# A change to a kernel

A Trainium2 kernel in raw Bass. Each change is traced through the code before it is run; then its result is given, and at the end why.

## The inputs

From the reference program:

~~~python
D_MODEL = 1024
BATCH = 1
SEQ = 512
DEPTH = 1
N_HEADS = 16
N_KV_HEADS = 2
GROUP = N_HEADS // N_KV_HEADS
HEAD_DIM = 64
WINDOW = 128
BLOCK = 128
ATTN_SCALE = 1.0 / math.sqrt(HEAD_DIM)
NEG_INF = -1e30
POOL_WINDOWS = (2, 4, 8, 16)
N_POOL_GROUPS = len(POOL_WINDOWS)
POOL_GROUP = 128
POOL_W = N_POOL_GROUPS * POOL_GROUP
Q_W = N_HEADS * HEAD_DIM
KV_W = N_KV_HEADS * HEAD_DIM
IN_W = Q_W + 2 * KV_W + POOL_W + 2 * D_MODEL
SPLITS = (Q_W, Q_W + KV_W, Q_W + 2 * KV_W, Q_W + 2 * KV_W + POOL_W, Q_W + 2 * KV_W + POOL_W + D_MODEL)
PEER_HEADS = 8
N_KEYS = 128
N_EXPERTS = N_KEYS * N_KEYS
D_KEY = 256
D_HALF = D_KEY // 2
PEER_TOPK = 16
PEER_CHUNK = 128
EPS = 1e-5
MIX_WIDTH = D_MODEL
ATTN_WIDTH = MIX_WIDTH // 2
ATTN_HEADS = ATTN_WIDTH // HEAD_DIM
SGU_WIDTH = MIX_WIDTH - ATTN_WIDTH
SGU_GROUP_DIM = 64
SGU_GROUPS = SGU_WIDTH // SGU_GROUP_DIM
SGU_CHUNK = 128
DILATED_PATTERNS = ((128, 1), (512, 4), (2048, 16))
BLOCK_Q = 128
ROPE_THETA = 500000.0
def setup_inputs(seed=0):
    out = dict(first_inputs(seed))
    for name, value in second_inputs(seed + 1).items():
        if name != "x":
            out[name + "_2"] = value
    return out
def setup_inputs(seed=0):
    import zlib
    import numpy as np
    out = dict(_drawn_inputs(seed))
    spreads = {}
    factors = {'attn_sinks': 5.386, 'sgu_ln_gain_2': 6.123, 'sgu_ln_bias_2': 33.727}
    for name, (base, spread) in spreads.items():
        noise = np.random.default_rng([zlib.crc32(name.encode()), seed]).standard_normal(out[name].shape)
        drawn = base * np.exp(spread * noise) if base else spread * noise
        out[name] = __import__('jax').numpy.asarray(drawn.astype(out[name].dtype))
    for name, factor in factors.items():
        out[name] = (out[name] * factor).astype(out[name].dtype)
    return out
~~~

## The kernel

This version passes the check below. Parts that the changes do not touch are left out, as marked.

~~~python
from contextlib import ExitStack
import numpy as np
import concourse.bass as bass
from concourse import mybir
BF16, F32, F32R, I32, U32 = mybir.dt.bfloat16, mybir.dt.float32, mybir.dt.float32r, mybir.dt.int32, mybir.dt.uint32
ALU, ACT, AX = mybir.AluOpType, mybir.ActivationFunctionType, mybir.AxisListType
P = 128
SEQ, D = 512, 1024
TILES = SEQ // P
CHUNKS = D // P
ITEM = 2048
RAW, SPLIT = 3, 3
HEADS, KV_HEADS, DH = 16, 2, 64
Q_W, KV_W, POOL_W = HEADS * DH, KV_HEADS * DH, 512
WINDOWS = (2, 4, 8, 16)
PAD = 16
EPS1 = 1e-5
SCALE = DH ** -0.5
MASKED = -1e30
PHEADS, KEYS, TOPK = 8, 128, 16
# ... lines 21 to 23 left out
J = 4
# ... lines 25 to 30 left out
HEADS2, W2 = 8, 512
EPS2, LN_EPS = 1e-6, 1e-5
ROT_HALF = 8
FF = 2816
FF_CHUNKS = FF // P
FF_PARTS = (12, 10)
def value_order():
    late, spilled = list(range(EARLY, GROUPS)), list(range(SPILLED))
    order = list(range(SPILLED, EARLY))
    while late or spilled:
        if late:
            order.append(late.pop(0))
        if spilled and len(spilled) >= len(late):
# ... lines 44 to 50 stand in the diff
        ("g_post_ffn", 1024)]
def spans(table):
    at, out = 0, {}
    for name, width in table:
# ... lines 55 to 57 left out
class Engine:
    def __init__(self, sem):
        self.sem, self.count, self.waited, self.steps = sem, 0, {}, []
    def do(self, build, *after, tell=True):
        waits = []
        for sem, value in after:
            if self.waited.get(id(sem), 0) < value:
                self.waited[id(sem)] = value
                waits.append((sem, value))
        self.steps.append((waits, build, tell))
        if tell:
            self.count += 1
            return (self.sem, self.count)
    def start_dma(self, build, sem, total, *after):
        self.do(lambda: build().then_inc(sem, 16), *after, tell=False)
        return (sem, total)
    def run(self, eng):
        for waits, build, tell in self.steps:
# ... lines 76 to 80 left out
class Slot:
    def __init__(self, ap):
        self.ap, self.free = ap, ()
# ... lines 84 to 89 stand in the diff
def build(nc, t, out):
    col, n_col = spans(COLUMNS)
    tab, n_tab = spans(TABLES)
    row, n_row = spans(ROWS)
    with ExitStack() as ctx:
# ... lines 95 to 97 left out
        top = [base]
        def fixed(name, shape, dt=F32):
            size = int(np.prod(shape)) * 4
            tensor = nc.alloc_sbuf_tensor_at(name, [P] + shape, dt, offset=top[0])
            top[0] += -(-size // 32) * 32
            return tensor
        columns = fixed("columns", [n_col])
        tables = fixed("tables", [n_tab])
        v_sink_rows = fixed("v_sink_rows", [144])
# ... lines 107 to 113 stand in the diff
        area_size = nc.sbuf_usable_end - area
        def place(name, at, shape, dt=F32):
            assert at % 32 == 0 and at + int(np.prod(shape)) * 4 <= area_size, (name, area_size)
            return nc.alloc_sbuf_tensor_at(name, [P] + shape, dt, offset=area + at)
        def column(name, c=None):
            s = col[name]
            return columns[:, s] if c is None else columns[:, s.start + c:s.start + c + 1]
        def table(name):
# ... lines 122 to 127 stand in the diff
            return pe.do(lambda: T.matmul(o, l, r, start=start, stop=stop), *after, tell=tell)
        def mm3(o, l, r, start, stop, *after, tell=False):
            mm(o, l[0], r[0], start, False, *after)
            mm(o, l[0], r[1], False, False)
            return mm(o, l[1], r[0], False, stop, tell=tell)
        def turn(o, i, *after, tell=False):
            return pe.do(lambda: T.transpose(o, i, ident), *after, tell=tell)
        def activation(o, i, f, *after, **kw):
            return act.do(lambda: A.activation(o, i, f, **kw), *after)
        def tt_op(eng, builder, o, a, b, op, *after):
            return eng.do(lambda: builder.tensor_tensor(o, a, b, op), *after)
        def vv(o, a, b, op, *after):
            return tt_op(dve, V, o, a, b, op, *after)
        def vs(o, a, s1, op0, *after, s2=None, op1=ALU.bypass):
            return dve.do(lambda: V.tensor_scalar(o, a, s1, s2, op0, op1), *after)
        def stt(o, a, s, b, op0, op1, *after):
            return dve.do(lambda: V.scalar_tensor_tensor(out=o, in0=a, scalar=s, in1=b, op0=op0, op1=op1), *after)
        def split(high, low, x, *after, low_on=None):
            h = activation(high, x, ACT.Copy, *after)
            eng, builder = low_on or (pool, G)
            return h, tt_op(eng, builder, low, x, high.bitcast(F32), ALU.subtract, h, *after)
        small_sem, x_sem = sem("small_loaded"), [sem(f"x_loaded_{n}") for n in range(TILES)]
        for n in range(TILES):
            src = t["x"][n * P:(n + 1) * P, :]
            sp.start_dma(lambda n=n, src=src: S.dma_start(resid[:, n, :], src), x_sem[n], 16)
        smalls = [(columns[:, :], t["columns"]), (tables[:, :], t["tables"]),
                  (v_sink_rows[:, :], t["rows"][0:1, 0:144].to_broadcast([P, 144]))]
        for dst, src in smalls:
            act.start_dma(lambda dst=dst, src=src: A.dma_start(dst, src), small_sem, 0)
        small = (small_sem, 16 * len(smalls))
        x_in = [(x_sem[n], 16) for n in range(TILES)]
        b_v_row, sink_row = v_sink_rows[:, 0:128], v_sink_rows[:, 128:144]
        items = []
# ... lines 161 to 165 left out
        def load_item(n):
# ... lines 167 to 170 left out
            sp.start_dma(lambda: S.dma_start(raw_items[r][:, 0:width], items[n]), raw_sem[r], 0, *raw_free[r])
        def split_item(n):
# ... lines 173 to 176 left out
            there = (raw_sem[r], 16 * (n // RAW + 1))
# ... lines 178 to 209 left out
        for at, g in enumerate(ORDER):
            items += v_items(g)
            if at + AHEAD < GROUPS and ORDER[at + AHEAD] >= EARLY:
                items += u_items(ORDER[at + AHEAD])
# ... lines 214 to 232 stand in the diff
            chunks = [4] * (k_items - 1) + [k_last]
            def products(bank, kk, tile, w, there):
                for c in range(chunks[kk]):
                    first, last = kk == 0 and c == 0, kk == k_items - 1 and c == chunks[kk] - 1
# ... lines 237 to 250 left out
            out_banks = [banks.next() for _ in range(TILES)]
            for kk in range(k_items):
                n, w, there = take()
                dones = [products(out_banks[tile], kk, tile, w, there) for tile in range(TILES)]
# ... lines 255 to 265 stand in the diff
                    if 0 <= step - k < count:
                        stages[k](step - k)
        def rms_stages(src, width, eps, srcs_ready, extra=(), on_scalar=False):
            def square(tile):
# ... lines 270 to 278 left out
                made["var"] = vs(stats[:, 4 + tile:5 + tile], stats[:, tile:tile + 1], 1.0 / width, ALU.mult, a,
                                 s2=eps, op1=ALU.add)
            def root(tile, var):
# ... lines 282 to 290 stand in the diff
            def scale(tile):
                inv = root(tile, var[tile])
                s = normed.next()
                on_way[tile] = s, activation(s.ap[:, 0:width], src(tile), ACT.Copy, inv, *s.free,
# ... lines 295 to 368 stand in the diff
                masked = stt(s.ap[:, 2 * b:2 * b + 2, 0:n],
                             bank.ap.rearrange("p (h k) -> p h k", h=2)[:, :, 0:n], SCALE, mask,
                             ALU.mult, ALU.add, done, *s.free)
# ... lines 372 to 378 stand in the diff
            x = state[u]
            s, st, n = x["s"], x["st"], x["n"]
# ... lines 381 to 385 left out
        def probabilities(u):
            x = state[u]
            s, st, n = x["s"], x["st"], x["n"]
            total, sink_e, inv = (st.ap[:, k, :] for k in (1, 2, 3))
# ... lines 390 to 395 left out
        def turn_probabilities(u):
            x = state[u]
# ... lines 398 to 404 stand in the diff
                x["c"] = activation(pt.ap[:, kb, :], bank.ap, ACT.Copy, done, *pt.free)
                bank.free = (x["c"],)
# ... lines 407 to 474 stand in the diff
            made["ya", c] = activation(ya[:, c, :], bank, ACT.Copy, done, attended)
            return made["ya", c]
        feature_major(ot, 8, ya_finish)
        ot_read = (pe.sem, pe.count)
# ... lines 479 to 488 stand in the diff
        merged = (place("merged_high", 16384, [CHUNKS, SEQ], F32R), place("merged_low", 32768, [CHUNKS, SEQ], F32R))
        gate = Ring([place(f"gate_{n}", POOL_AT + n * 2048, [SEQ])[:, :] for n in range(4)])
        for s in gate.slots:
            s.free = (*y_ready, done)
        for pair in range(4):
            a_items = take()
            halves = {}
            for kind, bias in (("a", "b_ga"), ("p", "b_gp")):
                n, w, there = a_items if kind == "a" else take()
                for e in range(2):
                    c = 2 * pair + e
                    bank = banks.next()
                    for k in range(CHUNKS):
                        done = mm3(bank.ap, tuple(h[:, k * 256 + e * P:k * 256 + (e + 1) * P] for h in w),
                                   tuple(h[:, k, :] for h in xt), k == 0, k == CHUNKS - 1, *there, *bank.free,
                                   tell=(k == CHUNKS - 1))
# ... lines 505 to 509 left out
            n, w, there = take()
            for e in range(2):
                c = 2 * pair + e
                bank = banks.next()
                for k in range(4):
                    done = mm3(bank.ap, tuple(h[:, k * 256 + e * P:k * 256 + (e + 1) * P] for h in w),
                               tuple(h[:, k, :] for h in ypt), k == 0, k == 3, *there, *y_ready, *bank.free,
                               tell=(k == 3))
# ... lines 518 to 525 left out
        x_ready = ga.free
        added = {}
        def residual_add(half):
            def finish(tile, bank, done):
                r = resid[:, tile, half * 512:(half + 1) * 512]
                added[tile] = vv(r, r, bank, ALU.add, done)
                return added[tile]
            return finish
# ... lines 534 to 540 stand in the diff
        sub_keys = place("sub_keys", 24576, [2 * PHEADS, KEYS])
        query = Ring([place(f"query_{n}", 32768 + n * 2048, [SEQ])[:, :] for n in range(2)])
        key_score = Ring([place(f"key_score_{n}", 36864 + n * 2048, [TILES, KEYS])[:, :, :] for n in range(2)])
# ... lines 544 to 576 left out
        def top16(v, i, x, *after):
            a = dve.do(lambda: V.max(v[:, 0:8], x), *after)
            dve.do(lambda: V.max_index(i[:, 0:8], v[:, 0:8], x), a)
            b = dve.do(lambda: V.match_replace(x, v[:, 0:8], x, LOWEST), (dve.sem, dve.count))
# ... lines 581 to 599 left out
        spill = nc.dram_tensor("spilled_hidden", [SPILLED, P, J * SEQ], F32, kind="Internal").ap()
# ... lines 601 to 604 left out
        def hidden_steps(g, j, ring):
# ... lines 606 to 622 left out
            if j == J - 1 and g < SPILLED:
# ... lines 624 to 626 left out
                st = act.start_dma(lambda: A.dma_start(spill[g], src), spill_sem[k], spills[k], a)
# ... lines 628 to 632 left out
        def reload_hidden(g):
# ... lines 634 to 637 left out
            there = act.start_dma(lambda: A.dma_start(dst, spill[g]), reload_sem[k], reloads[k], *slot.free,
# ... lines 639 to 643 left out
        for tile in range(TILES):
            def half(x, which):
                return x[:, tile, :, :].rearrange("p (h two) k -> p two h k", two=2)[:, which, :, :]
            a = vv(cand[:, :, :].rearrange("p h (a b) -> p h a b", a=TOPK),
                   half(top_v, 0).unsqueeze(3).to_broadcast([P, PHEADS, TOPK, TOPK]),
                   half(top_v, 1).unsqueeze(2).to_broadcast([P, PHEADS, TOPK, TOPK]), ALU.add, keys_done,
                   (dve.sem, dve.count))
# ... lines 651 to 660 left out
            for which, at, dst, f in ((0, a_f, first, fa), (1, b_f, second, fb)):
                flat = at.rearrange("p h k -> p (h k)")
                x = vv(same[:, :, :], iota_k, flat.unsqueeze(2).to_broadcast([P, PAIRS, TOPK]), ALU.is_equal, f,
                       as_float, (dve.sem, dve.count))
# ... lines 665 to 675 left out
            for k, src in enumerate((first, second, gate_w)):
                done = turn(bank.ap[:, k * P:(k + 1) * P], src.rearrange("p h k -> p (h k)"), looked, y, *bank.free,
                            tell=(k == 2))
# ... lines 679 to 682 left out
        chosen = (dve.sem, dve.count)
        gates = nc.dram_tensor("expert_gates", [GATE_CHUNKS, KEYS, KEYS, GATE_T], F32, kind="Internal").ap()
        staged = Ring([place(f"staged_{n}", 24576 + n * 16384, [KEYS, GATE_T])[:, :, :] for n in range(2)])
        hot_i, hot_high, hot_low = (
            Ring([place(f"{name}_{n}", 57344 + (at + n) * 2048, [4, KEYS], F32R)[:, :, :] for n in range(depth)])
            for name, at, depth in (("hot_i", 0, 4), ("hot_j_high", 4, 3), ("hot_j_low", 7, 3)))
        stored_sem = [sem(f"gates_stored_{n}") for n in range(2)]
# ... lines 690 to 697 stand in the diff
                return
            tok = 4 * quad
# ... lines 700 to 723 left out
        steps, between = early_steps(), len(early) * CHUNKS
# ... lines 725 to 755 left out
        gates_built = (pe.sem, pe.count)
# ... lines 757 to 763 left out
        def load_gates(at):
# ... lines 765 to 769 left out
            gate_there[g] = (s, act.start_dma(lambda: A.dma_start(s.ap, src), gate_sem[at % 2], 16 * (at // 2 + 1),
# ... lines 771 to 815 left out
        experts_done = (pe.sem, pe.count)
        row_sem = [sem(f"row_loaded_{n}") for n in range(4)]
        def load_row(name, first, last, at, k, *after):
            width = row[last].stop - row[first].start
            dst = place(name, at, [width])
            src = t["rows"][0:1, row[first].start:row[last].stop].to_broadcast([P, width])
            return dst, act.start_dma(lambda: A.dma_start(dst[:, :], src), row_sem[k], 16, *after)
# ... lines 823 to 825 left out
        var = {}
        def final_square(tile):
            square(tile)
            var[tile] = made["var"]
        def final_scale(tile):
# ... lines 831 to 837 stand in the diff
        pos_i = place("pos_i", 65536, [TILES], I32)
        pos_f = place("pos_f", 65568, [TILES])
# ... lines 840 to 850 left out
        masks_in = act.start_dma(lambda: A.dma_start(times_never[:, :], t["dilated_masks"]), masks_sem, 16, *x_ready)
# ... lines 852 to 863 left out
        for part in (part1, part2, part3):
# ... lines 865 to 877 left out
        u_gate = place("u_gate", 24576, [TILES, W2])
# ... lines 879 to 897 left out
        for tile in range(TILES):
# ... lines 899 to 903 left out
            after = (made["qk", 0, tile], made["qk", 1, tile], rope_ready, (dve.sem, dve.count))
# ... lines 905 to 908 left out
        for which, dst in ((0, q2t), (1, k2t)):
# ... lines 910 to 921 left out
        projected = (pe.sem, pe.count)
# ... lines 923 to 925 left out
        o2 = place("o2", 0, [TILES, W2])
# ... lines 927 to 929 left out
        def scores2(u):
            tile, c = units2[u]
            n = (tile + 1) * P
# ... lines 933 to 939 stand in the diff
            state[u] = dict(s=score2.next(), st=stat2.next(), n=n, banks=two)
        def maximum2(u):
# ... lines 942 to 949 left out
        def exponents2(u):
            x = state[u]
            s, n = x["s"], x["n"]
            for par in range(2):
                x["e"] = activation(s.ap[:, par, 0:n], s.ap[:, par, 0:n], ACT.Exp, x["m"],
                                    bias=x["st"].ap[:, 0, par:par + 1])
# ... lines 956 to 964 left out
        def turn_probabilities2(u):
            x = state[u]
# ... lines 967 to 973 stand in the diff
                x["c"] = activation(pt.ap[:, par, 0:n], bank.ap[:, 0:n], ACT.Copy, done, *pt.free)
                bank.free = (x["c"],)
            s.free = (done,)
# ... lines 977 to 983 stand in the diff
                    done = mm(bank.ap[:, par * DH:(par + 1) * DH], x["pt"].ap[:, par, kb * P:(kb + 1) * P],
                              v2[:, kb, head * DH:(head + 1) * DH], kb == 0, kb == tile, x["c"],
# ... lines 986 to 991 left out
            made["o2", tile] = o
# ... lines 993 to 1012 left out
        def gain(tile):
            v = v_gate[:, tile, :]
            b = stt(v, v, stats[:, 8 + tile:9 + tile], ln_rows[:, 0:W2], ALU.mult, ALU.mult, made["deviation"],
# ... lines 1016 to 1022 stand in the diff
            made["gated"] = stt(u, bank.ap[:, 0:256].rearrange("p (n f) -> p n f", n=TILES), column("b_spatial", g), u,
                                ALU.add, ALU.mult, done, *(made[id(u_gate), k] for k in range(TILES)))
            bank.free = (made["gated"],)
        gating = [lambda: centre(0), lambda: centre(1), lambda: centre(2), lambda: centre(3), deviation,
# ... lines 1027 to 1039 stand in the diff
        x_ready = made["normed"]
        y2 = place("y2", 0, [TILES, D])
        turned_all = (pe.sem, pe.count)
        g_pm, g_pm_in = load_row("g_post_mix_row", "g_post_mix", "g_post_mix", 61440, 2, attended2, attended2_d,
                                 turned_all)
        def y_finish(half):
            def finish(tile, bank, done):
# ... lines 1047 to 1051 left out
        out_done = (pe.sem, pe.count)
# ... lines 1053 to 1055 left out
        def add_stages(y, gain, gain_in, srcs_ready):
            square, root = rms_stages(y, D, EPS2, srcs_ready, on_scalar=True)
            var = {}
            def stats_of(tile):
                square(tile)
                var[tile] = made["var"]
            def add(tile):
                added[tile] = add_normed(y(tile), gain, gain_in, tile, root(tile, var[tile]))
# ... lines 1064 to 1070 stand in the diff
        down = place("down", 49152, [TILES, D])
        act_g = Ring([place(f"act_g_{n}", 65536 + n * 2048, [SEQ])[:, :] for n in range(4)])
        normed_done = (*x_ready, (pe.sem, pe.count), (dve.sem, dve.count))
# ... lines 1074 to 1077 left out
        for part, chunks in enumerate(FF_PARTS):
            for pair in range(chunks // 2):
                silu = []
                for kind in range(2):
                    n, w, there = take()
# ... lines 1083 to 1116 left out
            ff_free = ((pe.sem, pe.count),)
            x_ready = keep_x
        out_sem = sem("out_stored")
        down_in = dict(added)
        def store(tile):
            sp.start_dma(lambda: S.dma_start(out[tile * P:(tile + 1) * P, :], resid[:, tile, :]), out_sem, 0,
                         added[tile])
        in_turn(add_stages(lambda n: down[:, n, :], g_pf, g_pf_in, lambda n: (down_in[n],)) + [store])
        sp.do(None, (out_sem, 16 * TILES), *all_stored, *(made["spilled", g] for g in range(SPILLED)), tell=False)
# ... lines 1126 to 1128 left out
        def _(e):
            sp.run(e)
        @block.scalar
        def _(e):
            act.run(e)
        @block.vector
        def _(e):
            dve.run(e)
        @block.gpsimd
        def _(e):
            pool.run(e)
# ... lines 1140 to 1146 stand in the diff
    out = []
    for c in range(c0, c1, 512):
# ... lines 1149 to 1152 left out
def lay_out(i):
    w_in = i["w_in"][0]
    k0, v0 = Q_W, Q_W + KV_W
# ... lines 1156 to 1167 stand in the diff
    items += row_items(i["w_o"][0], 0, D)
    items += column_items(i["w_query"][0], 0, 2048)
# ... lines 1170 to 1172 left out
    gate, up = column_items(i["w_gate_2"][0], 0, FF), column_items(i["w_up_2"][0], 0, FF)
    at = 0
    for chunks in FF_PARTS:
# ... lines 1176 to 1180 left out
    for n, x in enumerate(items):
        weights[n, :, :x.shape[1]] = x
# ... lines 1183 to 1190 stand in the diff
    rows = [b[v0:p0], i["attn_sinks"][0], i["ln_final_g"], i["post_mix_norm_2"][0], i["sgu_ln_gain_2"][0],
            i["sgu_ln_bias_2"][0], i["post_ffn_norm_2"][0]]
# ... lines 1193 to 1212 left out
    count = np.minimum(np.arange(1, PAD + 1)[None, :], np.array(WINDOWS)[:, None]).astype(np.float32)
    freq = np.float32(500000.0) ** (-np.arange(0, 16, 2, dtype=np.float32) / np.float32(16))
    every = lambda r: np.broadcast_to(np.asarray(r, np.float32).reshape(1, -1), (P, np.size(r)))
    parts = [np.eye(P), every(np.arange(P)), every(np.arange(TOPK)), np.where(near, 0.0, MASKED), every(1 / count),
             every(freq)]
    masks = [times, np.where(times > 0, 0.0, MASKED)]
    return tuple(np.ascontiguousarray(np.concatenate(x, axis=1).astype(np.float32)) for x in (parts, masks))
# ... lines 1220 to 1231 left out
~~~

## The check

Each version is built for the chip and then run in the instruction-level simulator with its race detector on. The run must end, and the outputs must be finite and agree with the reference within bounds. A version can fail by a data race, a semaphore race, a deadlock, NaN or inf, wrong values, a read of memory that it has not written, or a refusal by the build. The simulator fills memory that was never written with NaN and refuses most reads of bytes that still belong to an earlier tile.

## Change 1, to the kernel above

~~~diff
--- before.py
+++ after.py
@@ -44,7 +44,7 @@
             order.append(spilled.pop(0))
     return order
 ORDER = value_order()
-COLUMNS = [("b_q", 8), ("b_k", 2), ("b_pool", 4), ("b_ga", 8), ("b_gp", 8), ("g_mix", 8), ("g_ffn", 8),
+COLUMNS = [("b_q", 8), ("b_k", 1), ("b_pool", 4), ("b_ga", 8), ("b_gp", 8), ("g_mix", 8), ("g_ffn", 8),
            ("pool_scale", 4), ("g_pre_mix", 8), ("g_out", 8), ("g_pre_ffn", 8), ("b_spatial", 8)]
 TABLES = [("ident", 128), ("iota", 128), ("iota_k", 16), ("window_mask", 256), ("inv_count", 64), ("inv_freq", 8)]
 ROWS = [("b_v", 128), ("sinks", 16), ("g_final", 1024), ("g_post_mix", 1024), ("ln_gain", 512), ("ln_bias", 512),
@@ -84,6 +84,10 @@
 class Ring:
     def __init__(self, aps):
         self.slots, self.n = [Slot(a) for a in aps], 0
+    def part(self, first, last):
+        ring = Ring([])
+        ring.slots = self.slots[first:last]
+        return ring
     def next(self):
         self.n += 1
         return self.slots[(self.n - 1) % len(self.slots)]
@@ -107,7 +111,10 @@
         neg_sinks = fixed("neg_sinks", [HEADS])
         stats = fixed("stats", [16])
         resid = fixed("resid", [TILES, D])
-        xt = (fixed("xt_high", [CHUNKS, SEQ], F32R), fixed("xt_low", [CHUNKS, SEQ], F32R))
+        xt_low_at = top[0]
+        xt_low, xt_high = fixed("xt_low", [CHUNKS, SEQ], F32R), fixed("xt_high", [CHUNKS, SEQ], F32R)
+        xt = (xt_high, xt_low)
+        xt_gained = nc.alloc_sbuf_tensor_at("xt_gained", [P, CHUNKS, SEQ], F32, offset=xt_low_at)
         raw_items = [fixed(f"raw_{n}", [ITEM]) for n in range(RAW)]
         split_items = [(fixed(f"high_{n}", [ITEM], F32R), fixed(f"low_{n}", [ITEM], F32R)) for n in range(SPLIT)]
         area = top[0]
@@ -122,6 +129,7 @@
             return tables[:, tab[name]]
         ident = table("ident")
         banks = Ring([ctx.enter_context(nc.psum_tensor(f"bank_{n}", [P, 512], F32))[:, :] for n in range(8)])
+        attn_banks, fill_banks = banks.part(0, 6), banks.part(6, 8)
         pe, act, dve, pool, sp = (Engine(sem(n)) for n in ("pe_done", "act_done", "dve_done", "pool_done", "sp_done"))
         V, A, T, G, S = nc.vector, nc.scalar, nc.tensor, nc.gpsimd, nc.sync
         def mm(o, l, r, start, stop, *after, tell=False):
@@ -214,19 +222,25 @@
         for n in range(peer_at, n_w):
             items.append(w_all[n])
         start_stream()
-        def feature_major(x, chunks, finish):
+        def feature_major(*args):
+            for _ in feature_steps(*args, banks):
+                pass
+        def feature_steps(x, chunks, finish, ring):
             for pair in range(chunks // 2):
                 n, w, there = take()
                 k = x_chunks(x)
                 for e in range(2):
-                    bank = banks.next()
+                    bank = ring.next()
                     for c in range(k):
                         done = mm3(bank.ap, tuple(h[:, c * 256 + e * P:c * 256 + (e + 1) * P] for h in w),
                                    tuple(h[:, c, :] for h in x), c == 0, c == k - 1,
                                    *there, *bank.free, *(x_ready if c == 0 else ()), tell=(c == k - 1))
+                        if c < k - 1:
+                            yield
                     if e == 1:
                         give_back(n, done)
                     bank.free = (finish(2 * pair + e, bank.ap, done),)
+                    yield
         def x_chunks(x):
             return x[0].shape[1]
         def token_major(x, k_items, finish, k_last=4, by_tile=False):
@@ -255,11 +269,10 @@
                 give_back(n, dones[-1])
             for tile, bank in enumerate(out_banks):
                 bank.free = (finish(tile, bank.ap, dones[tile]),)
-        NORM_AT = area_size // 32 * 32 - 16384
+        NORM_AT = area_size // 32 * 32 - 12288
         normed = Ring([place(f"normed_{n}", NORM_AT + n * 4096, [D])[:, :] for n in range(2)])
-        squared = Ring([place(f"squared_{n}", NORM_AT + 12288 + n * 2048, [D // 2]).bitcast(BF16)[:, :]
+        squared = Ring([place(f"squared_{n}", NORM_AT + 8192 + n * 2048, [D // 2]).bitcast(BF16)[:, :]
                         for n in range(2)])
-        gained = Ring([place(f"gained_{n}", NORM_AT + 8192 + n * 2048, [4, P])[:, :, :] for n in range(2)])
         def in_turn(stages, count=TILES):
             for step in range(count + len(stages) - 1):
                 for k in reversed(range(len(stages))):
@@ -282,9 +295,9 @@
                 b = activation(stats[:, 4 + tile:5 + tile], stats[:, 4 + tile:5 + tile], ACT.Sqrt, var)
                 return dve.do(lambda: V.reciprocal(stats[:, 8 + tile:9 + tile], stats[:, 4 + tile:5 + tile]), b)
             return square, root
-        def norm_stages(src, width, eps, gain, dst, chunk0, srcs_ready, dst_free=(), extra=()):
+        def norm_stages(src, width, eps, gain, chunk0, srcs_ready, dst_free=(), extra=()):
             square, root = rms_stages(src, width, eps, srcs_ready, extra)
-            var, on_way = {}, {}
+            var, on_way, gained = {}, {}, {}
             def stats_of(tile):
                 square(tile)
                 var[tile] = made["var"]
@@ -295,74 +308,78 @@
                                              scale=stats[:, 8 + tile:9 + tile])
             def turned(tile):
                 s, n = on_way[tile]
+                gained[tile] = []
                 for half in range(width // 512):
                     bank = banks.next()
                     for c in range(4):
                         f = (half * 4 + c) * P
                         done = turn(bank.ap[:, c * P:(c + 1) * P], s.ap[:, f:f + P], n, *bank.free, small,
                                     tell=(c == 3))
-                    g = gained.next()
                     c0 = col[gain].start + chunk0 + half * 4
-                    scaled = vv(g.ap, bank.ap.rearrange("p (c t) -> p c t", c=4),
-                                columns[:, c0:c0 + 4].unsqueeze(2).to_broadcast([P, 4, P]), ALU.mult,
-                                done, *g.free)
-                    bank.free = (scaled,)
                     where = (slice(None), slice(chunk0 + half * 4, chunk0 + half * 4 + 4),
                              slice(tile * P, (tile + 1) * P))
-                    g.free = split(dst[0][where], dst[1][where], g.ap, scaled, *dst_free)
+                    scaled = vv(xt_gained[where], bank.ap.rearrange("p (c t) -> p c t", c=4),
+                                columns[:, c0:c0 + 4].unsqueeze(2).to_broadcast([P, 4, P]), ALU.mult, done, *dst_free)
+                    bank.free = (scaled,)
+                    gained[tile].append((where, scaled))
                 s.free = (done,)
-                made["normed"] = g.free
-            return [stats_of, scale, turned]
+            def halves(tile):
+                for where, scaled in gained[tile]:
+                    made["normed"] = made["normed", tile] = split(xt_high[where], xt_low[where],
+                                                                  xt_gained[where], scaled)
+            return [stats_of, scale, turned, halves]
         made = {}
-        in_turn(norm_stages(lambda n: resid[:, n, :], D, EPS1, "g_mix", xt, 0, lambda n: (x_in[n],)))
+        in_turn(norm_stages(lambda n: resid[:, n, :], D, EPS1, "g_mix", 0, lambda n: (x_in[n],)))
         x_ready = made["normed"]
         ns = vs(neg_sinks[:, :], sink_row, -1.0, ALU.mult, small)
         qt = place("qt", 0, [CHUNKS, SEQ])
         ot = (place("ot_high", 16384, [CHUNKS, SEQ], F32R), place("ot_low", 32768, [CHUNKS, SEQ], F32R))
-        kt = place("kt", 49152, [KV_HEADS, SEQ])
+        kt = place("kt", 49152, [SEQ])
         v_tok = place("v_tok", 53248, [TILES, KV_W])
         score = Ring([place(f"score_{n}", 55296 + n * 4096, [4, 256])[:, :, :] for n in range(3)])
         prob_t = Ring([place(f"prob_t_{n}", 67584 + n * 4096, [2, 512])[:, :, :] for n in range(2)])
         head_stat = Ring([place(f"head_stat_{n}", 75776 + n * 128, [5, 4])[:, :, :] for n in range(4)])
-        o_tmp = Ring([place(f"o_tmp_{n}", 76288 + n * 2048, [4, P])[:, :, :] for n in range(2)])
+        padded = [place(f"padded_{n}", 76288 + n * 2112, [PAD + SEQ]) for n in range(4)]
         def q_finish(c, bank, done):
             made["q", c] = activation(qt[:, c, :], bank, ACT.Identity, done, bias=column("b_q", c))
             return made["q", c]
-        def k_finish(c, bank, done):
-            made["k", c] = activation(kt[:, c, :], bank, ACT.Identity, done, bias=column("b_k", c))
-            return made["k", c]
         feature_major(xt, 8, q_finish)
-        feature_major(xt, 2, k_finish)
         n, w, there = take()
+        bank = banks.next()
+        for c in range(CHUNKS):
+            done = mm3(bank.ap, tuple(h[:, c * P:(c + 1) * P] for h in w), tuple(h[:, c, :] for h in xt), c == 0,
+                       c == CHUNKS - 1, *there, *bank.free, tell=(c == CHUNKS - 1))
+        k_made = activation(kt[:, :], bank.ap, ACT.Identity, done, bias=column("b_k"))
+        bank.free = (k_made,)
         bank = banks.next()
         for tile in range(TILES):
             for c in range(CHUNKS):
                 done = mm3(bank.ap[:, tile * P:(tile + 1) * P], tuple(h[:, c, tile * P:(tile + 1) * P] for h in xt),
-                           tuple(h[:, c * P:(c + 1) * P] for h in w), c == 0, c == CHUNKS - 1, *there, *bank.free,
+                           tuple(h[:, (8 + c) * P:(9 + c) * P] for h in w), c == 0, c == CHUNKS - 1, *bank.free,
                            tell=(c == CHUNKS - 1))
         give_back(n, done)
         v_made = vv(v_tok[:, :, :], bank.ap.rearrange("p (n f) -> p n f", n=TILES),
                     b_v_row.unsqueeze(1).to_broadcast([P, TILES, KV_W]), ALU.add, done)
         bank.free = (v_made,)
-        units = [(blk, g, par) for blk in range(TILES) for g in range(KV_HEADS) for par in range(2)]
+        units = [(blk, g, four) for blk in range(TILES) for g in range(KV_HEADS) for four in range(2)]
         state = {}
         def scores(u):
-            blk, g, par = units[u]
-            rows = slice(par * DH, (par + 1) * DH)
+            blk, g, four = units[u]
+            rows = slice(g * DH, (g + 1) * DH)
             keys = slice(max(blk - 1, 0) * P, (blk + 1) * P)
             n = keys.stop - keys.start
             pair_banks = []
             for b in range(2):
-                bank = banks.next()
+                bank = attn_banks.next()
                 for e in range(2):
-                    c = 4 * g + 2 * b + e
-                    done = mm(bank.ap[:, e * 256:e * 256 + n], qt[rows, c, blk * P:(blk + 1) * P], kt[rows, g, keys],
-                              True, True, *bank.free, made["q", c], made["k", g], tell=(e == 1))
+                    c = 4 * four + 2 * b + e
+                    done = mm(bank.ap[:, e * 256:e * 256 + n], qt[rows, c, blk * P:(blk + 1) * P], kt[rows, keys],
+                              True, True, *bank.free, made["q", c], k_made, tell=(e == 1))
                 pair_banks.append((bank, done))
             state[u] = dict(s=score.next(), st=head_stat.next(), n=n, banks=pair_banks)
         def maximum(u):
             x = state[u]
-            blk, g, par = units[u]
+            blk, g, four = units[u]
             s, st, n = x["s"], x["st"], x["n"]
             mask = table("window_mask")[:, 256 - n:256].unsqueeze(1).to_broadcast([P, 2, n])
             for b, (bank, done) in enumerate(x["banks"]):
@@ -372,7 +389,7 @@
                 bank.free = (masked,)
             neg_max, sink_e = st.ap[:, 0, :], st.ap[:, 2, :]
             m = dve.do(lambda: V.tensor_reduce(neg_max, s.ap[:, :, 0:n], AX.X, ALU.max, negate=True), masked, *st.free)
-            own = slice(8 * g + par, 8 * g + 8, 2)
+            own = slice(8 * g + 4 * four, 8 * g + 4 * four + 4)
             x["m"] = vv(neg_max, neg_max, neg_sinks[:, own], ALU.min, m, ns)
             x["d"] = vv(sink_e, neg_max, sink_row[:, own], ALU.add, x["m"])
         def exponents(u):
@@ -398,7 +415,7 @@
             s, n = x["s"], x["n"]
             pt = x["pt"] = prob_t.next()
             for kb in range(n // P):
-                bank = banks.next()
+                bank = attn_banks.next()
                 for h in range(4):
                     done = turn(bank.ap[:, h * P:(h + 1) * P], s.ap[:, h, kb * P:(kb + 1) * P], x["p"], *bank.free,
                                 tell=(h == 3))
@@ -407,68 +424,73 @@
             s.free = (done,)
         def values(u):
             x = state.pop(u)
-            blk, g, par = units[u]
-            rows = slice(par * DH, (par + 1) * DH)
+            blk, g, four = units[u]
+            rows = slice(g * DH, (g + 1) * DH)
             nb = x["n"] // P
-            bank = banks.next()
+            bank = attn_banks.next()
             for kb in range(nb):
                 done = mm(bank.ap[rows, :], v_tok[:, blk - nb + 1 + kb, g * DH:(g + 1) * DH], x["pt"].ap[:, kb, :],
                           kb == 0, kb == nb - 1, x["c"], v_made, *bank.free, tell=(kb == nb - 1))
             x["pt"].free = (done,)
-            o = o_tmp.next()
-            c = dve.do(lambda: V.tensor_copy(o.ap[rows], bank.ap[rows, :].rearrange("p (c t) -> p c t", c=4)),
-                       done, *o.free)
-            bank.free = (c,)
-            where = (rows, slice(4 * g, 4 * g + 4), slice(blk * P, (blk + 1) * P))
-            o.free = split(ot[0][where], ot[1][where], o.ap[rows], c, low_on=(dve, V))
-            return o.free
-        def attend(count, scores, maximum, exponents, probabilities, turn_probabilities, values, between=None):
+            where = (rows, slice(4 * four, 4 * four + 4), slice(blk * P, (blk + 1) * P))
+            bank.free = split(ot[0][where], ot[1][where], bank.ap[rows, :].rearrange("p (c t) -> p c t", c=4), done,
+                              low_on=(dve, V))
+            return bank.free
+        def attend(count, scores, maximum, exponents, probabilities, turn_probabilities, values, fill, fills,
+                   between=None):
+            parts, filled = 3 * (count + 3), 0
+            def some_fill(part):
+                nonlocal filled
+                while filled < part * fills // parts:
+                    next(fill)
+                    filled += 1
             for s in range(count + 3):
                 if s < count:
                     scores(s)
+                some_fill(3 * s + 1)
                 if 0 <= s - 1 < count:
                     exponents(s - 1)
                 if 0 <= s - 2 < count:
                     probabilities(s - 2)
                     turn_probabilities(s - 2)
+                some_fill(3 * s + 2)
                 if s < count:
                     maximum(s)
                 if s >= 3:
                     last = values(s - 3)
+                some_fill(3 * s + 3)
                 if between:
                     between(s)
             return last
-        o_ready = attend(len(units), scores, maximum, exponents, probabilities, turn_probabilities, values)
+        zeroed = [dve.do(lambda p=p: V.memset(p[:, 0:PAD], 0.0), *x_ready) for p in padded]
+        def padded_finish(g, bank, done):
+            made["padded", g] = activation(padded[g][:, PAD:], bank, ACT.Identity, done, *x_ready,
+                                           bias=column("b_pool", g))
+            return made["padded", g]
+        o_ready = attend(len(units), scores, maximum, exponents, probabilities, turn_probabilities, values,
+                         feature_steps(xt, 4, padded_finish, fill_banks), 4 * CHUNKS)
         attended = (pe.sem, pe.count)
         POOL_AT = 49152
-        padded = Ring([place(f"padded_{n}", POOL_AT + n * 2112, [PAD + SEQ])[:, :] for n in range(2)])
-        sums = [place(f"sums_{n}", POOL_AT + 4224 + n * 2112, [PAD + SEQ]) for n in range(2)]
-        pooled = [place(f"pooled_{n}", POOL_AT + 8448 + n * 2048, [SEQ]) for n in range(4)]
-        w_group = place("w_group", POOL_AT + 16640, [4, P])
-        ypt = (place("ypt_high", POOL_AT + 18688, [4, SEQ], F32R), place("ypt_low", POOL_AT + 26880, [4, SEQ], F32R))
-        y_groups = Ring([place(f"y_group_{n}", POOL_AT + n * 2048, [SEQ])[:, :] for n in range(2)])
+        sums = [place(f"sums_{n}", POOL_AT + n * 2112, [PAD + SEQ]) for n in range(2)]
+        w_group = place("w_group", POOL_AT + 4224, [4, P])
+        ypt = (place("ypt_high", POOL_AT + 6272, [4, SEQ], F32R), place("ypt_low", POOL_AT + 14464, [4, SEQ], F32R))
+        y_groups = Ring([place(f"y_group_{n}", POOL_AT + 22656 + n * 2048, [SEQ])[:, :] for n in range(2)])
         group_sem = sem("group_matrices_loaded")
         w_group_in = act.start_dma(lambda: A.dma_start(w_group[:, :, :], t["w_pool_grp"]), group_sem, 16, attended,
                                    *o_ready)
-        zeroed = [dve.do(lambda s=s: V.memset(s.ap[:, 0:PAD], 0.0), attended, *o_ready) for s in padded.slots]
-        def pool_finish(g, bank, done):
-            p = padded.next()
-            a = activation(p.ap[:, PAD:], bank, ACT.Identity, done, *zeroed, *p.free, bias=column("b_pool", g))
-            src, reach, last = p.ap, 1, a
+        for g in range(4):
+            p, reach, last = padded[g], 1, made["padded", g]
+            src = p
             for k in range(g + 1):
-                dst = sums[k % 2][:, :]
+                dst = sums[k % 2]
                 lo = 2 * reach - 1
-                last = vv(dst[:, lo:], src[:, lo:], src[:, lo - reach:PAD + SEQ - reach], ALU.add, last, *zeroed)
+                last = vv(dst[:, lo:], src[:, lo:], src[:, lo - reach:PAD + SEQ - reach], ALU.add, last, *zeroed,
+                          attended, (dve.sem, dve.count))
                 src, reach = dst, 2 * reach
-            o = pooled[g][:, :]
             inv = table("inv_count").rearrange("p (g k) -> p g k", g=4)[:, g, :]
-            b = stt(o[:, PAD:], src[:, 2 * PAD:], 1.0 / WINDOWS[g], p.ap[:, 2 * PAD:], ALU.mult, ALU.subtract, last)
-            b = vv(o[:, 0:PAD], src[:, PAD:2 * PAD], inv, ALU.mult, b)
-            b = vv(o[:, 0:PAD], o[:, 0:PAD], p.ap[:, PAD:2 * PAD], ALU.subtract, b)
-            p.free = (b,)
-            made["pooled"] = b
-            return a
-        feature_major(xt, 4, pool_finish)
+            b = vv(src[:, PAD:2 * PAD], src[:, PAD:2 * PAD], inv, ALU.mult, last, small)
+            stt(p[:, 2 * PAD:], src[:, 2 * PAD:], 1.0 / WINDOWS[g], p[:, 2 * PAD:], ALU.mult, ALU.subtract, last)
+            made["pooled"] = vv(p[:, PAD:2 * PAD], src[:, PAD:2 * PAD], p[:, PAD:2 * PAD], ALU.subtract, b)
         ya = place("ya", 0, [CHUNKS, SEQ])
         x_ready_norm, x_ready = x_ready, o_ready
         def ya_finish(c, bank, done):
@@ -479,10 +501,10 @@
         x_ready = x_ready_norm
         for g in range(4):
             bank = banks.next()
-            done = mm(bank.ap, w_group[:, g, :], pooled[g][:, :], True, True, made["pooled"], w_group_in, *bank.free,
+            done = mm(bank.ap, w_group[:, g, :], padded[g][:, PAD:], True, True, made["pooled"], w_group_in, *bank.free,
                       tell=True)
             y = y_groups.next()
-            a = vs(y.ap, bank.ap, column("pool_scale", g), ALU.mult, done, *y.free, made["pooled"])
+            a = vs(y.ap, bank.ap, column("pool_scale", g), ALU.mult, done, *y.free)
             bank.free = (a,)
             y.free = split(ypt[0][:, g, :], ypt[1][:, g, :], y.ap, a, low_on=(dve, V))
         y_ready = y.free
@@ -534,7 +556,7 @@
         for half in range(2):
             token_major(merged, 2, residual_add(half), by_tile=(half == 1))
         mixed_in = (pe.sem, pe.count)
-        in_turn(norm_stages(lambda n: resid[:, n, :], D, EPS1, "g_ffn", xt, 0, lambda n: (added[n],),
+        in_turn(norm_stages(lambda n: resid[:, n, :], D, EPS1, "g_ffn", 0, lambda n: (added[n],),
                             extra=(*y_ready, *x_ready)))
         x_ready = made["normed"]
         hidden = Ring([place(f"hidden_{n}", n * 8192, [J, SEQ])[:, :, :] for n in range(AHEAD)])
@@ -690,8 +712,7 @@
         for s in hot_i.slots + hot_high.slots + hot_low.slots + staged.slots:
             s.free = (chosen, pairs_ready, done)
         quads = SEQ // 4
-        hot_banks, out_banks, hidden_banks = Ring([]), Ring([]), Ring([])
-        hot_banks.slots, out_banks.slots, hidden_banks.slots = banks.slots[0:3], banks.slots[3:6], banks.slots[6:8]
+        hot_banks, out_banks, hidden_banks = banks.part(0, 3), banks.part(3, 6), banks.part(6, 8)
         hot = {}
         def one_hots(quad):
             if quad >= quads:
@@ -831,7 +852,7 @@
             r = resid[:, tile, :]
             added[tile] = stt(r, r, stats[:, 8 + tile:9 + tile], g_final[:, :], ALU.mult, ALU.mult,
                               root(tile, var[tile]), g_final_in)
-        in_turn([final_square, final_scale] + norm_stages(lambda n: resid[:, n, :], D, EPS2, "g_pre_mix", xt, 0,
+        in_turn([final_square, final_scale] + norm_stages(lambda n: resid[:, n, :], D, EPS2, "g_pre_mix", 0,
                                                           lambda n: (added[n],)))
         x_ready = made["normed"]
         scaled_all = added[TILES - 1]
@@ -933,7 +954,7 @@
             two = []
             for par in range(2):
                 rows = slice(par * DH, (par + 1) * DH)
-                bank = banks.next()
+                bank = attn_banks.next()
                 done = mm(bank.ap[:, 0:n], q2t[rows, c, tile * P:(tile + 1) * P], k2t[rows, c, 0:n], True, True,
                           made["t", 0, tile], *(made["t", 1, k] for k in range(tile + 1)), *bank.free, tell=True)
                 two.append((bank, done))
@@ -967,7 +988,7 @@
             s, n = x["s"], x["n"]
             pt = x["pt"] = prob2.next()
             for par in range(2):
-                bank = banks.next()
+                bank = attn_banks.next()
                 for kb in range(n // P):
                     done = turn(bank.ap[:, kb * P:(kb + 1) * P], s.ap[:, par, kb * P:(kb + 1) * P], x["p"],
                                 *bank.free, tell=(kb == n // P - 1))
@@ -977,7 +998,7 @@
         def values2(u):
             x = state.pop(u)
             tile, cc = units2[u]
-            bank = banks.next()
+            bank = attn_banks.next()
             for par in range(2):
                 head = 2 * cc + par
                 for kb in range(tile + 1):
@@ -1016,7 +1037,7 @@
                     ln_rows_in)
             made["v_normed"] = vv(v, v, ln_rows[:, W2:2 * W2], ALU.add, b)
         def mix(g):
-            bank = banks.next()
+            bank = attn_banks.next()
             done = mm(bank.ap[:, 0:256], w_sp[:, g, :], v_gate[:, :, g * DH:(g + 1) * DH], True, True,
                       made["v_normed"], causal, *bank.free, tell=True)
             u = u_gate[:, :, g * DH:(g + 1) * DH]
@@ -1027,13 +1048,13 @@
                   lambda: gain(0), lambda: gain(1), lambda: gain(2), lambda: gain(3),
                   *((lambda g=g: (mix(g), mix(g + 1))) for g in range(0, 8, 2))]
         attend(len(units2), scores2, maximum2, exponents2, probabilities2, turn_probabilities2, values2,
-               between=lambda s: gating[s]() if s < len(gating) else None)
+               iter(()), 0, between=lambda s: gating[s]() if s < len(gating) else None)
         gated = made["gated"]
         attended2 = (pe.sem, pe.count)
         attended2_d = (dve.sem, dve.count)
-        gate_norm = norm_stages(lambda n: u_gate[:, n, :], W2, EPS2, "g_out", xt, 4, lambda n: (gated,),
+        gate_norm = norm_stages(lambda n: u_gate[:, n, :], W2, EPS2, "g_out", 4, lambda n: (gated,),
                                 dst_free=(projected,), extra=(attended2,))
-        attn_norm = norm_stages(lambda n: o2[:, n, :], W2, EPS2, "g_out", xt, 0, lambda n: (made["o2", n],),
+        attn_norm = norm_stages(lambda n: o2[:, n, :], W2, EPS2, "g_out", 0, lambda n: (made["o2", n],),
                                 dst_free=(projected,), extra=(attended2,))
         in_turn([lambda n, f=f, g=g: (f if n < TILES else g)(n % TILES) for f, g in zip(gate_norm, attn_norm)],
                 2 * TILES)
@@ -1064,7 +1085,7 @@
             return [stats_of, add]
         y_in = dict(added)
         in_turn(add_stages(lambda n: y2[:, n, :], g_pm, g_pm_in, lambda n: (y_in[n],))
-                + norm_stages(lambda n: resid[:, n, :], D, EPS2, "g_pre_ffn", xt, 0, lambda n: (added[n],),
+                + norm_stages(lambda n: resid[:, n, :], D, EPS2, "g_pre_ffn", 0, lambda n: (added[n],),
                               dst_free=(out_done,)))
         x_ready = made["normed"]
         ff = (place("ff_high", 0, [FF_PARTS[0], SEQ], F32R), place("ff_low", 24576, [FF_PARTS[0], SEQ], F32R))
@@ -1140,7 +1161,7 @@
         @block.tensor
         def _(e):
             pe.run(e)
-WEIGHTS_BEFORE_PEER = 4 + 1 + 1 + 4 + 2 + 12 + 4 + 8
+WEIGHTS_BEFORE_PEER = 4 + 1 + 4 + 2 + 12 + 4 + 8
 def column_items(w, c0, c1, k=CHUNKS):
     return [w[:, c:c + 256].reshape(k, P, 256).transpose(1, 0, 2).reshape(P, k * 256) for c in range(c0, c1, 256)]
 def row_items(w, c0, c1):
@@ -1156,12 +1177,12 @@
     p0 = v0 + KV_W
     ga0 = p0 + POOL_W
     gp0 = ga0 + D
-    kk = [w_in[:, k0 + g * DH:k0 + (g + 1) * DH] for g in (0, 0, 1, 1)]
-    items = column_items(w_in, 0, Q_W)
-    items += column_items(np.concatenate(kk, axis=1), 0, 256)
-    items.append(w_in[:, v0:v0 + KV_W].reshape(CHUNKS, P, KV_W).transpose(1, 0, 2).reshape(P, -1))
+    q_order = np.arange(Q_W).reshape(KV_HEADS, CHUNKS, DH).transpose(1, 0, 2).reshape(-1)
+    items = column_items(w_in[:, q_order], 0, Q_W)
+    items.append(np.concatenate([w_in[:, c:c + KV_W].reshape(CHUNKS, P, KV_W).transpose(1, 0, 2).reshape(P, -1)
+                                 for c in (k0, v0)], axis=1))
     items += column_items(w_in, p0, ga0)
-    items += column_items(i["w_attn_up"][0], 0, D)
+    items += column_items(i["w_attn_up"][0][q_order], 0, D)
     ga, gp, up = column_items(w_in, ga0, gp0), column_items(w_in, gp0, gp0 + D), column_items(i["w_pool_up"][0], 0, D, 4)
     for c in range(4):
         items += [ga[c], gp[c], up[c]]
@@ -1183,8 +1204,7 @@
     def cols(v):
         return v.reshape(-1, P).T
     b = i["b_in"][0]
-    bk = [b[k0 + g * DH:k0 + (g + 1) * DH] for g in (0, 0, 1, 1)]
-    columns = [cols(b[:Q_W]), cols(np.concatenate(bk)), cols(b[p0:ga0]), cols(b[ga0:gp0]), cols(b[gp0:]),
+    columns = [cols(b[:Q_W][q_order]), cols(b[k0:v0]), cols(b[p0:ga0]), cols(b[ga0:gp0]), cols(b[gp0:]),
                cols(i["ln_mix_g"][0]), cols(i["ln_ffn_g"][0]), cols(i["pool_scale"][0]), cols(i["pre_mix_norm_2"][0]),
                cols(i["attn_out_norm_2"][0]), cols(i["sgu_out_norm_2"][0]), cols(i["pre_ffn_norm_2"][0]),
                i["sgu_b_spatial_2"][0].T]
~~~

### Trace

1. Hunks in order.
- COLUMNS: `b_k` shrinks to 1 column. `Ring.part` shares Slot objects.
- `xt_low` is placed before `xt_high`; `xt_gained` is an F32 alias on the bytes of `xt_low`.
- `attn_banks` = banks 0-5, `fill_banks` = banks 6-7.
- `feature_major` becomes a generator, `feature_steps`.
- NORM_AT moves up 4096; the gained ring goes.
- `norm_stages` has a fourth stage, `halves`.
- `kt` shrinks to [512]; `padded` becomes four buffers from 76288; `o_tmp` goes.
- K and V share one item; heads are reordered by g and `four`.
- `values` splits straight from PSUM; `attend` takes fills.
- Pool part: `sums`, `w_group`, `ypt` and `y_groups` move, and pooling is in place in `padded`.
- Call sites drop `xt`; the second layer uses `attn_banks`.
- Host: item counts, `q_order`, K columns.

2. In-place split. `scaled` (DVE) writes `xt_gained[where]`. `split` lets ACT read it into `xt_high`, then pool computes x - high into `xt_low` at the same addresses, after `h`. Same element positions, same 4-byte size, and `h` orders the ACT read before the pool write. Operands of pool are SBUF, which is legal for it. Earlier PE reads of `xt` precede the turn whose `done` DVE awaits. Sound.

3. Norm scratch. `normed` is 2 x 4096 and `squared` 2 x 2048, total 12288, ending where the old 16384-byte region ended. It is a subset of the old region, so later phases gain no new overlap from it. Slot `s.free = (done,)` still guards `normed`.

4. Space. Fixed bytes: columns 81 x 4 = 324, padded to 352; tables 2400; v_sink_rows 576; neg_sinks 64; stats 64; resid 16384; xt 32768; raw 24576; split 49152; sum 126336. From 212992 that leaves 86656 less the unseen base. `padded` ends at 76288 + 4 x 2112 = 84736. The old `ypt_low` already ended at 49152 + 26880 + 8192 = 84224, so `padded` ends 512 above it. The base lines are left out; no refusal is shown.

5. `padded` against `normed` and `head_stat`. With base 0, `normed` starts at 74368 and overlaps `padded`. The memsets and `padded_finish` wait `*x_ready`, the last ACT and pool halves, which follow the last `scaled`, which follows the last turn read of `normed`. The `head_stat` ring ends at 75776 + 512 = 76288, exactly where `padded` begins. No contact.

6. Heads. `q_order` reshapes (2, 8, 64) and transposes: chunk c holds head c of g 0 in rows 0-63 and head 8 + c in rows 64-127. `scores` uses rows of g and c = 4*four + 2b + e; sinks slice 8g + 4*four, four wide. `ot` chunk 4*four onward, rows g; `w_attn_up` rows are permuted alike. For u = (0,1,1): heads 12-15, chunks 4-7, rows 64-127. Consistent. K bias column is `b[k0:v0]`, 128 values. K weights lie at columns 0-1023 of the item, V at `(8 + c) * P`. V matmuls drop `*there`, but the K matmul before them on PE waited for it. WEIGHTS_BEFORE_PEER drops by the one merged item.

7. Fills. units = 16, parts = 57, fills = 32. Generator yields: each of 4 banks gives 7 inner yields plus one, 32 in all. At part 1, 32//57 = 0; part 2 gives 1; part 57 gives 32. All steps including both `give_back` calls run. Nothing else in `attend` calls `take`. Fill banks 6-7 and attention banks 0-5 are disjoint, so interleaved accumulation groups never share a bank.

8. `values`: ACT reads PSUM rows, then DVE tensor_tensor with one PSUM input and one SBUF input waits `h`. The Trainium skill's PSUM page allows at most one tensor input from PSUM for VectorE; there is one. `bank.free` holds both.

9. Pooling. For g = 3 the steps alternate `sums[0]`, `sums[1]`, lo = 1, 3, 7, 15; each reads from index lo - reach = 0, 1, 3, 7, which the previous step wrote. `attended` and the DVE count guard `sums` over `kt` and `v_tok`. `stt` writes columns from 32, the final `vv` columns 16-31; they do not overlap. The group matmul reads `padded[g][:, PAD:]` after `made["pooled"]`. This closes.

10. New addresses, bytes in area: `sums` 49152-53376, `w_group` 53376-55424, `ypt_high` 55424-63616, `ypt_low` 63616-71808, `y_groups` 71808-75904. Over `score`, `prob_t` and `head_stat` the writes come after `attended`-ordered work. Now what comes next at POOL_AT? The unchanged line `place(f"gate_{n}", POOL_AT + n * 2048, [SEQ])` with n up to 3: gate_0 49152, gate_1 51200, gate_2 53248, gate_3 55296-57344. Does gate_3 meet `ypt_high`? Yes: bytes 55424-57344, 1920 bytes, which are tokens 0-479 of `ypt_high[:, 0, :]`. Previously `ypt_high` began at 49152 + 18688 = 67840, clear of the gates; the old buffers under the gates were already dead.

11. Are the readers of `ypt` finished when gate_3 is written? `s.free = (*y_ready, done)` covers only the splits that write `ypt` and the last `w_group` matmul. The readers come later, inside the pair loop: `tuple(h[:, k, :] for h in ypt)`, k = 0..3, in all four pairs. Lines 505-509, which use the gate slots, are left out. The printed nest has two kinds by two e per pair and a ring of four, so gate_3 would be the fourth activation of pair 0. Whatever the count per pair, any use of slot 3 falls during this loop.

12. Does any wait order the two? In pair 0 the fourth product's `done` would release the gate_3 write, while PE goes straight on to `mm3` with `ypt`, waiting only `*there, *y_ready, *bank.free`. The bank is the next in a ring of eight, so its `free` refers to the use eight allocations back, not to the fourth gate. PE therefore reads `ypt_high[:, 0, :]` while the gate_3 write is unordered with it. In later pairs the read also finds gate values in place of pooled ones, so on a chip values would be wrong as well.

13. Remaining places. Second-layer use of `attn_banks` shares the Slot objects, so `free` carries over; `iter(())` with 0 fills never calls `next`. The g_ffn norm overlaps `y_groups` but waits `extra=(*y_ready, *x_ready)`. No further fault appears.

14. Weighing. The one fault found is gate_3 over `ypt_high`: unordered accesses of the same SBUF bytes, which the race detector should meet in the gating loop ahead of any output comparison. On a chip, corrupted sums would follow. The forecast is a data race; the unseen gate lines leave slight doubt.

Verdict before the run: it fails with a data race (chance of passing: 4 in 100).

### Result

The version failed with a data race.

~~~text
RaceCondition: Single-core race (core 0)
WRITE(gate_3_102) without proper synchronization with prior op READ(ypt_high_92) which is PE instruction #949, but this WRITE is only synchronized with PE instructions through #936.
Prior Instruction I-11525 :  PE Matmult out=[dt.float32@bank_3_set:[[512, 128], [1, 512]]] in=[dt.float32r@ypt_high_92_set:[[2048, 128], [1, 512]], dt.float32r@high_1_63_set+128:[[2048, 128], [1, 128]]] start_tensor_calc=True stop_tensor_calc=False tile_size=(128, 128) tile_position=(0, 0) 
Current Instruction I-1606 : ACT Activation wait:S[pe_done]>=117 out=[dt.float32@gate_3_102_set:[[512, 128], [1, 512]]] in=[dt.float32@bank_1_set:[[512, 128], [1, 512]], dt.float32@columns_49_set+22:[[81, 128], [1, 1]], 1, 0] func=ActivationFunctionType.Sigmoid  update:S[act_done]++1
~~~

## Trying a fix

Steps 10 to 12 found it: the ACT Sigmoid `WRITE(gate_3_102)`, ordered only through PE #936, meets `READ(ypt_high_92)` of PE #949. The gates need bytes whose readers already precede `done`; `padded`, from 76288, supplies them, without moving the pooling buffers.

~~~diff
--- before.py
+++ after.py
@@ -510,5 +510,5 @@
         y_ready = y.free
         merged = (place("merged_high", 16384, [CHUNKS, SEQ], F32R), place("merged_low", 32768, [CHUNKS, SEQ], F32R))
-        gate = Ring([place(f"gate_{n}", POOL_AT + n * 2048, [SEQ])[:, :] for n in range(4)])
+        gate = Ring([place(f"gate_{n}", 76288 + n * 2048, [SEQ])[:, :] for n in range(4)])
         for s in gate.slots:
             s.free = (*y_ready, done)
~~~

The gates now take 76288 to 84480, inside `padded` and clear of `ypt`, which ends at 71808. Their `free` holds the last group matmul, the last reader of `padded`. The first new overlap to come is with the norm scratch, but the `g_ffn` norm gets `x_ready`, the last gate use, through `extra`. No space is added. Left-out gate lines and a fault hidden behind the first remain the risk. Chance of passing: 85 in 100.

The patched version passed the check.

The run bears out the cause and the new address: no race is left in this check, and `g_ffn` norm passed too, though nothing was run on a chip. The patch cures the fault by giving the gates the bytes of `padded`, whose last reader is already in their `free`; it adds no wait and gives up no part of the change. That `x_ready` is the last gate use rested on left-out lines.

## Why change 1 failed

The rule, that live bytes may not be overwritten by a write that is not ordered after their readers, comes from the code and the message; the Trainium skill's overview says engines run in parallel and unsynced access to the same memory is a hazard. Before the change `ypt_high` began at 67840, which kept the gates clear of it. On a chip the kernel is harmed: later pairs still read `ypt_high`, likely as gate values (not run).

The trace in hindsight. Steps 10 to 12 decided it, and their numbers hold. Step 11 rested on left-out lines for the gate order; `columns_49_set+22` in the message confirms it, since `b_gp` starts at column 21 and its chunk 1 is the fourth gate of pair 0. Step 4 left the base unseen; the build went through to the race detector. The patched version keeps the moved `ypt`, the split from PSUM and the fills unchanged, so the doubts closed in steps 2, 7, 8 and 9 stand as closed under this check. The wrong values of step 12 were not seen in a run.

To carry over. When a change repacks buffers placed by hand at byte offsets, recompute the ranges of all the buffers, unchanged ones included, that can meet the new ones, whatever base their offsets are written from. Where two overlap, check that the first write of the later one is ordered after the last reader, not only the writer, of the earlier one.
